# A change to a kernel

A Trainium2 kernel in Tile. Each change is traced through the code before it is run; then its result is given, and at the end why.

## The inputs

From the reference program:

~~~python
D_MODEL = 2048
BATCH = 1
SEQ = 256
DEPTH = 1
N_MEM = 256
EPS = 1e-6
GLA_HEADS = 4
GLA_DV = D_MODEL // 2
GLA_DK = GLA_DV // 2
GLA_HK = GLA_DK // GLA_HEADS
GLA_HV = GLA_DV // GLA_HEADS
GLA_GATE_RANK = 16
GLA_GATE_NORM = 16.0
GLA_CHUNK = 64
POOL_WIDTH = D_MODEL // 2
POOL_WINDOWS = (2, 4, 8, 16)
POOL_GROUPS = len(POOL_WINDOWS)
POOL_GW = POOL_WIDTH // POOL_GROUPS
N_BRANCH = 2
CROSS_HEADS = 4
CROSS_HD = D_MODEL // CROSS_HEADS
D_FF = 256 * ((8 * D_MODEL // 3 + 255) // 256)
CONV_W = 3
OFF_K = GLA_DK
OFF_V = 2 * GLA_DK
OFF_R = OFF_V + GLA_DV
OFF_A = OFF_R + GLA_DV
OFF_P = OFF_A + GLA_GATE_RANK
OFF_G = OFF_P + POOL_WIDTH
D_IN = OFF_G + N_BRANCH * D_MODEL
kernel_name = "gla_pool_gated_hybrid_block"
_drawn_inputs = setup_inputs
def setup_inputs(seed: int = 0) -> dict:
    key = jax.random.key(seed)
    ks = jax.random.split(key, 24)
    L, D = DEPTH, D_MODEL
    nrm = lambda k, shape, fan_in: jax.random.normal(k, shape, jnp.float32) * (fan_in ** -0.5)
    gain = lambda k, shape: 1.0 + 0.02 * jax.random.normal(k, shape, jnp.float32)
    return {
        "x": jax.random.normal(ks[0], (BATCH, SEQ, D), jnp.float32),
        "mem": jax.random.normal(ks[1], (BATCH, N_MEM, D), jnp.float32),
        "g_mix": gain(ks[2], (L, D)),
        "w_in": nrm(ks[3], (L, D, D_IN), D),
        "w_a2": nrm(ks[4], (L, GLA_GATE_RANK, GLA_DK), GLA_GATE_RANK),
        "b_a": 0.1 * jax.random.normal(ks[5], (L, GLA_DK), jnp.float32),
        "g_gla": gain(ks[6], (L, GLA_DV)),
        "w_pool": nrm(ks[7], (L, POOL_GROUPS, POOL_GW, POOL_GW), POOL_GW),
        "pool_scale": gain(ks[8], (L, POOL_WIDTH)),
        "w_branch": nrm(ks[9], (L, GLA_DV + POOL_WIDTH, D), GLA_DV),
        "w_out": nrm(ks[10], (L, D, D), D),
        "g_cross": gain(ks[11], (L, D)),
        "g_mem": gain(ks[12], (L, D)),
        "w_cq": nrm(ks[13], (L, D, D), D),
        "w_ckv": nrm(ks[14], (L, D, 2 * D), D),
        "w_co": nrm(ks[15], (L, D, D), D),
        "g_ffn": gain(ks[16], (L, D)),
        "w_up": nrm(ks[17], (L, D, 2 * D_FF), D),
        "conv_w": nrm(ks[18], (L, CONV_W, 2 * D_FF), CONV_W),
        "conv_b": 0.02 * jax.random.normal(ks[19], (L, 2 * D_FF), jnp.float32),
        "w_down": nrm(ks[20], (L, D_FF, D), D_FF),
        "g_final": gain(ks[21], (D,)),
    }
def setup_inputs(seed=0):
    import zlib
    import numpy as np
    out = dict(_drawn_inputs(seed))
    spreads = {}
    factors = {'g_mix': 3.438,
     'b_a': 4.264,
     'g_gla': 8.0,
     'pool_scale': 6.565,
     'g_cross': 8.0,
     'g_mem': 8.0,
     'g_ffn': 15.7,
     'conv_b': 15.169,
     'g_final': 7.62}
    for name, (base, spread) in spreads.items():
        noise = np.random.default_rng([zlib.crc32(name.encode()), seed]).standard_normal(out[name].shape)
        drawn = base * np.exp(spread * noise) if base else spread * noise
        out[name] = __import__('jax').numpy.asarray(drawn.astype(out[name].dtype))
    for name, factor in factors.items():
        out[name] = (out[name] * factor).astype(out[name].dtype)
    return out
~~~

## The kernel

This version passes the check below.

~~~python
from contextlib import ExitStack
import concourse.bass as bass
import concourse.tile as tile
from concourse import mybir
from concourse._compat import with_exitstack
F32 = mybir.dt.float32
F32R = mybir.dt.float32r
U32 = mybir.dt.uint32
AF = mybir.ActivationFunctionType
ALU = mybir.AluOpType
AX = mybir.AxisListType
P = 128
T = 256
D = 2048
NC = D // P
M = 256
EPS = 1e-6
HEADS = 4
FF_TILES = 44
THIRDS = ((0, 16), (16, 32), (32, 44))
ORDER = []
for _j in range(FF_TILES):
    ORDER.append(("up", _j))
    for _n, (_a, _b) in enumerate(THIRDS):
        if _j == min(_b, FF_TILES - 1):
            ORDER.append(("down", _n))
V_MIX, V_CROSS, V_MEM, V_FFN, V_FINAL = 0, 16, 32, 48, 64
V_BA, V_GLA, V_POOL = 80, 84, 92
V_CB, V_CW = 100, 188
V_ALL = V_CW + 264
WINDOWS = (2, 4, 8, 16)
LEVELS = (1, 2, 4, 8, 16, 32, 64)
N_MASK = 1 + len(LEVELS)
LOOK = 3
class Weights:
    def __init__(self, nc, raw, parts):
        self.nc, self.raw, self.parts = nc, raw, parts
        self.todo, self.made, self.loaded, self.at = [], {}, {}, 0
    def plan(self, aps):
        first = len(self.todo)
        self.todo += aps
        return first
    def load_pieces(self, i, n):
        ap = self.todo[i]
        t = self.raw.tile([P, ap.shape[1]], F32, tag="raw", name=f"raw{i}", padded_shape=[P, 2080])
        self.loaded[i] = t
        step = ap.shape[1] // n
        return [lambda s=slice(j * step, (j + 1) * step): self.nc.sync.dma_start(t[:, s], ap[:, s]) for j in range(n)]
    def load(self, i):
        if i < len(self.todo) and i not in self.loaded:
            self.load_pieces(i, 1)[0]()
    def pieces(self, i, n):
        self.load(i)
        t = self.loaded.pop(i)
        half = t.shape[1] // 2
        out = []
        for h in range(2):
            hi = self.parts.tile([P, half], F32R, tag="wh", name=f"wh{i}_{h}", padded_shape=[P, 1040])
            lo = self.parts.tile([P, half], F32R, tag="wl", name=f"wl{i}_{h}", padded_shape=[P, 1040])
            out.append((hi, lo))
        self.made[i] = out
        step = t.shape[1] // n
        def make(j):
            hi, lo = out[j * step // half]
            at = j * step % half
            src, hi, lo = t[:, j * step : (j + 1) * step], hi[:, at : at + step], lo[:, at : at + step]
            return self.nc.scalar.copy(hi, src), self.nc.vector.tensor_sub(lo, src, hi.bitcast(F32))
        return [lambda j=j: make(j) for j in range(n)]
    def split(self, i):
        if i >= len(self.todo) or i in self.made:
            return
        for make in self.pieces(i, 2):
            make()
    def get(self, i):
        for j in range(i, i + LOOK):
            self.split(j)
        return self.made.pop(i)
class Act:
    def __init__(self, pool, n, name):
        self.tiles = [pool.tile([P, 2, 512], F32R, tag="u", name=f"{name}{i}") for i in range((n + 1) // 2)]
    def both(self, c):
        return self.tiles[c // 2][:, c % 2, :]
    def hi(self, c):
        return self.tiles[c // 2][:, c % 2, 0:T]
    def lo(self, c):
        return self.tiles[c // 2][:, c % 2, T : 2 * T]
@with_exitstack
def block(ctx, tc, xT, memT, vecs, masks, wa2, wpool, w_va, w_in, w_branch, w_out, w_ckv_k, w_ckv_v, w_cq, w_co, w_up, w_down, out):
    nc = tc.nc
    PS = bass.MemoryType.PSUM
    const = ctx.enter_context(tc.tile_pool(name="const", bufs=1))
    raw = ctx.enter_context(tc.tile_pool(name="raw", bufs=2))
    parts = ctx.enter_context(tc.tile_pool(name="parts", bufs=5))
    big = ctx.enter_context(tc.tile_pool(name="big", bufs=30))
    sm = ctx.enter_context(tc.tile_pool(name="sm", bufs=2))
    mm = ctx.enter_context(tc.tile_pool(name="mm", bufs=4, space=PS))
    aux = ctx.enter_context(tc.tile_pool(name="aux", bufs=4, space=PS))
    W = Weights(nc, raw, parts)
    def flat(ap):
        return ap.rearrange("p k m -> p (k m)")
    va0 = W.plan([flat(w_va[h][:, 8 * j : 8 * j + 8, :]) for h in range(HEADS) for j in range(2)])
    in0 = W.plan([flat(w_in[m]) for m in range(56)])
    br0 = W.plan([flat(w_branch[m]) for m in range(NC)])
    out0 = W.plan([flat(w_out[m]) for m in range(NC)])
    ck0 = W.plan([flat(w_ckv_k[m]) for m in range(NC)])
    cv0 = W.plan([flat(w_ckv_v[g][:, 4 * j : 4 * j + 4, :]) for g in range(4) for j in range(4)])
    cq0 = W.plan([flat(w_cq[m]) for m in range(NC)])
    co0 = W.plan([flat(w_co[m]) for m in range(NC)])
    up0, down0 = {}, {}
    for kind, i in ORDER:
        if kind == "up":
            up0[i] = W.plan([flat(w_up[i + g * FF_TILES]) for g in range(2)])
        else:
            a, b = THIRDS[i]
            down0[i] = W.plan([flat(w_down[m][:, a:b, :]) for m in range(NC)])
    x = [big.tile([P, 4, T], F32, tag="u", name=f"x{i}") for i in range(4)]
    def xc(c):
        return x[c // 4][:, c % 4, :]
    vec = const.tile([P, V_ALL], F32, name="vec")
    nc.sync.dma_start(vec[:, 0:V_CB], vecs[:, 0:V_CB])
    def load_x(i):
        nc.sync.dma_start(x[i // 2][:, 2 * (i % 2) : 2 * (i % 2) + 2, :], xT[:, 2 * i : 2 * i + 2, :])
    for i, piece in enumerate(W.load_pieces(va0, 4) + W.load_pieces(va0 + 1, 4)):
        load_x(i)
        piece()
    nc.sync.dma_start(vec[:, V_CB:], vecs[:, V_CB:])
    eps_t = const.tile([P, 1], F32, name="eps_t")
    nc.vector.memset(eps_t, EPS)
    ones = const.tile([P, P], F32, name="ones")
    ident = const.tile([P, P], F32, name="ident")
    nc.vector.memset(ones, 1.0)
    scrap = const.tile([P, 1], F32, name="scrap")
    nc.scalar.activation(scrap, eps_t, AF.Square)
    def col(base, c):
        return vec[:, base + c : base + c + 1]
    pe = {}
    def behind(f, *args):
        with tc.issue_after(pe["last"].ins):
            return f(*args)
    def in_order(made, f):
        with ExitStack() as stack:
            for ins in made or ():
                stack.enter_context(tc.issue_after(ins.ins))
            return f()
    def split_gain(src, act, c, base):
        return (
            nc.scalar.activation(act.hi(c), src, AF.Identity, scale=col(base, c)),
            nc.vector.scalar_tensor_tensor(act.lo(c), src, col(base, c), act.hi(c).bitcast(F32), ALU.mult, ALU.subtract),
        )
    def split_plain(src, act, c):
        nc.scalar.copy(act.hi(c), src)
        nc.vector.tensor_sub(act.lo(c), src, act.hi(c).bitcast(F32))
    class Sum:
        def __init__(self, name, eng=None):
            self.acc = sm.tile([P, T], F32, tag="acc", name=f"acc_{name}", bufs=2)
            self.n, self.name, self.eng = 0, name, eng or nc.vector
        def square(self, src):
            sq = sm.tile([P, T], F32, tag="sq", name=f"sq_{self.name}_{self.n}", bufs=3)
            return sq, nc.scalar.activation(sq, src, AF.Square)
        def add(self, src):
            self.n += 1
            if self.n == 1:
                nc.scalar.activation(self.acc, src, AF.Square)
                return
            sq, a = self.square(src)
            return a, self.eng.tensor_add(self.acc, self.acc, sq)
        def cols(self, extra=None):
            ps = aux.tile([P, 2], F32, tag="aux", name=f"cps_{self.name}")
            for t in range(2):
                s = slice(t * P, (t + 1) * P)
                nc.tensor.matmul(ps[:, t : t + 1], lhsT=self.acc[:, s], rhs=ones[:, 0:1], start=True, stop=extra is None)
                if extra is not None:
                    nc.tensor.matmul(ps[:, t : t + 1], lhsT=extra[:, s], rhs=ones[:, 0:1], start=False, stop=True)
            v, y, z, r = (const.tile([P, 2], F32, name=f"rc{i}_{self.name}") for i in range(4))
            nc.vector.tensor_scalar(v, ps, 1.0 / D, EPS, ALU.mult, ALU.add)
            nc.scalar.activation(y, v, AF.Sqrt)
            nc.vector.reciprocal(y, y)
            nc.vector.tensor_mul(z, y, y)
            nc.vector.scalar_tensor_tensor(z, z, -0.5, v, ALU.mult, ALU.mult)
            nc.vector.scalar_tensor_tensor(r, z, 1.5, y, ALU.add, ALU.mult)
            return r
        def rows(self, rc, keep=True):
            ps = aux.tile([P, T], F32, tag="aux", name=f"rps_{self.name}")
            diag = sm.tile([P, T], F32, tag="sq", name=f"diag_{self.name}", bufs=3)
            for t in range(2):
                s = slice(t * P, (t + 1) * P)
                nc.vector.tensor_scalar(diag[:, s], ident, rc[:, t : t + 1], None, ALU.mult)
            nc.tensor.matmul(ps, lhsT=ones, rhs=diag, start=True, stop=True)
            if not keep:
                return ps
            r = const.tile([P, T], F32, tag="rB", name=f"rB_{self.name}", bufs=2)
            nc.vector.tensor_copy(r, ps)
            return r
    def rsqrt(r, s, scale, n, name):
        t1 = big.tile([P, 2, n], F32, tag="u", name=f"t1_{name}")
        t2 = big.tile([P, n], F32, tag="u", name=f"t2_{name}")
        v, y, z = t1[:, 0, :], t1[:, 1, :], t2
        nc.scalar.activation(y, s, AF.Ln, bias=eps_t, scale=scale)
        nc.vector.tensor_scalar(v, s, scale, EPS, ALU.mult, ALU.add)
        nc.scalar.activation(y, y, AF.Exp, scale=-0.5)
        nc.vector.tensor_mul(z, y, y)
        nc.vector.scalar_tensor_tensor(z, z, -0.5, v, ALU.mult, ALU.mult)
        nc.vector.scalar_tensor_tensor(r, z, 1.5, y, ALU.add, ALU.mult)
    def gemm(unit, act, name, n=NC):
        ps = mm.tile([P, 2 * T], F32, tag="mm", name=f"ps_{name}")
        products(ps, terms(W.get(unit), act, n))
        return ps
    def terms(wps, act, n):
        return [(wps[2 * k // n], k % (n // 2), act, k) for k in range(n)]
    def products(ps, terms, first=True, last=True):
        for i, ((hi, lo), k, act, c) in enumerate(terms):
            f = first and i == 0
            l = last and i == len(terms) - 1
            wh, wl = hi[:, k * P : (k + 1) * P], lo[:, k * P : (k + 1) * P]
            if f:
                nc.tensor.matmul(ps, lhsT=wh, rhs=act.both(c), start=True, stop=l, skip_group_check=True)
            pe["last"] = nc.tensor.matmul(ps[:, 0:T], lhsT=wl, rhs=act.hi(c), start=False, stop=l, skip_group_check=True)
            if not f:
                pe["last"] = nc.tensor.matmul(ps, lhsT=wh, rhs=act.both(c), start=False, stop=l, skip_group_check=True)
    def start_pair(units, act, name, n=NC, between=()):
        wps = [W.get(u) for u in units]
        pss = [mm.tile([P, 2 * T], F32, tag="mm", name=f"ps_{name}{i}") for i in range(2)]
        for half in range(2):
            for i in range(2):
                products(pss[i], terms(wps[i], act, n)[half * n // 2 : (half + 1) * n // 2], first=half == 0, last=half == 1)
                for f in between[2 * half + i : 2 * half + i + 1]:
                    behind(f)
        return pss
    def total(ps, name):
        t = sm.tile([P, T], F32, tag="ev", name=f"ev_{name}", bufs=3)
        nc.scalar.copy(t, ps[:, T : 2 * T])
        u = sm.tile([P, T], F32, tag="eu", name=f"eu_{name}", bufs=3)
        nc.vector.tensor_add(u, ps[:, 0:T], t)
        return u
    h = Act(big, NC, "h")
    ones_ps = aux.tile([P, P], F32, tag="aux", name="warm")
    for i in range(8):
        nc.tensor.matmul(ones_ps, lhsT=ones, rhs=ones, start=True, stop=True)
    s_mix, s_mix2 = Sum("mix"), Sum("mix2", nc.gpsimd)
    first = W.pieces(va0, 4) + W.pieces(va0 + 1, 4)
    made = None
    for i in range(8):
        for c in (2 * i, 2 * i + 1):
            made = in_order(made, lambda: split_gain(xc(c), h, c, V_MIX))
        made = in_order(made, first[i])
    todo = iter(range(NC))
    for i in (2, 3):
        for piece in W.pieces(va0 + i, 2):
            made = in_order(made, piece)
            for n in range((i - 1) * 2):
                in_order(made, lambda: (s_mix, s_mix2)[n % 2].add(xc(next(todo))))
    for c in todo:
        in_order(made, lambda: (s_mix, s_mix2)[c % 2].add(xc(c)))
    def const_loads():
        nc.sync.dma_start(mask, masks[:, 0 : N_MASK * P].rearrange("p (n i) -> p n i", i=P))
        nc.vector.tensor_copy(ident, mask[:, 0, :])
        nc.sync.dma_start(wa, wa2)
        for t in range(16):
            nc.gpsimd.memset(inv_f[:, t : t + 1], 1.0 / (t + 1))
    mask = big.tile([P, N_MASK, P], U32, tag="u", name="mask")
    wa = const.tile([16, 512], F32, name="wa")
    inv_f = const.tile([P, 16], F32, name="inv_f")
    v = [big.tile([P, HEADS, T], F32, tag="u", name=f"v{t}") for t in range(2)]
    a_sb = const.tile([P, 2, 16], F32, name="a_sb")
    va_ps = {}
    def va_unit(hd, j):
        if j == 0:
            va_ps[hd] = [mm.tile([P, 260], F32, tag="mm", name=f"va{hd}_{t}") for t in range(2)]
        wps = W.get(va0 + 2 * hd + j)
        for k in range(8):
            hi, lo = wps[k // 4]
            wh, wl = hi[:, (k % 4) * 260 : (k % 4 + 1) * 260], lo[:, (k % 4) * 260 : (k % 4 + 1) * 260]
            c = 8 * j + k
            for t in range(2):
                ps = va_ps[hd][t]
                xh, xl = h.hi(c)[:, t * P : (t + 1) * P], h.lo(c)[:, t * P : (t + 1) * P]
                nc.tensor.matmul(ps, lhsT=xh, rhs=wh, start=c == 0, stop=False)
                nc.tensor.matmul(ps, lhsT=xh, rhs=wl, start=False, stop=False)
                pe["last"] = nc.tensor.matmul(ps, lhsT=xl, rhs=wh, start=False, stop=c == NC - 1)
    def va_out(hd):
        for t in range(2):
            ps, r = va_ps[hd][t], rc[:, t : t + 1]
            nc.scalar.activation(v[t][:, hd, :], ps[:, 0:T], AF.Identity, scale=r)
            nc.vector.tensor_scalar(a_sb[:, t, 4 * hd : 4 * hd + 4], ps[:, T : T + 4], r, None, ALU.mult)
    for hd in range(HEADS):
        for j in range(2):
            va_unit(hd, j)
            if (hd, j) == (0, 1):
                const_loads()
            if (hd, j) == (1, 0):
                nc.vector.tensor_add(s_mix.acc, s_mix.acc, s_mix2.acc)
                rc = behind(s_mix.cols)
            if (hd, j) == (1, 1):
                va_out(0)
                rB = behind(s_mix.rows, rc)
        if hd:
            va_out(hd)
    rr = [big.tile([P, 4, T], F32, tag="u", name=f"rr{i}") for i in range(2)]
    gates = [big.tile([P, 2, 2, T], F32, tag="u", name=f"g{i}") for i in range(8)]
    kq = [big.tile([P, HEADS, T], F32, tag="u", name=f"kq{i}") for i in range(2)]
    k_t, q_t = kq
    og, op = Act(big, 8, "og"), Act(big, 8, "op")
    gla = {}
    def tile_k(hd):
        u = total(gemm(in0 + hd, h, f"k{hd}"), f"k{hd}")
        nc.vector.tensor_mul(k_t[:, hd, :], u, rB)
    def tile_q(hd):
        u = total(gemm(in0 + 4 + hd, h, f"q{hd}"), f"q{hd}")
        nc.vector.scalar_tensor_tensor(q_t[:, hd, :], u, P ** -0.5, rB, ALU.mult, ALU.mult)
    def tile_r(c):
        u = total(gemm(in0 + 8 + c, h, f"r{c}"), f"r{c}")
        nc.vector.scalar_tensor_tensor(u, u, 0.5, rB, ALU.mult, ALU.mult)
        r_c = rr[c // 4][:, c % 4, :]
        nc.scalar.activation(r_c, u, AF.Tanh)
        nc.vector.scalar_tensor_tensor(r_c, r_c, 1.0, u, ALU.add, ALU.mult)
    def tile_p(g, n):
        if n == 0:
            gla["pt", g] = big.tile([P, 2, 16 + T], F32, tag="u", name=f"pt{g}")
            nc.gpsimd.memset(gla["pt", g][:, :, 0:16], 0.0)
        u = total(gemm(in0 + 40 + 2 * g + n, h, f"p{g}_{n}"), f"p{g}_{n}")
        nc.vector.tensor_mul(gla["pt", g][:, n, 16 : 16 + T], u, rB)
    def tile_gate(m, n):
        u = total(gemm(in0 + (16 if m < 12 else 24) + 2 * m + n, h, f"g{m}_{n}"), f"g{m}_{n}")
        nc.vector.tensor_mul(u, u, rB)
        nc.scalar.activation(gates[m // 2][:, m % 2, n, :], u, AF.Tanh, scale=0.5)
    def decay_1():
        aps = aux.tile([16, T], F32, tag="aux", name="aps")
        for t in range(2):
            nc.tensor.transpose(aps[:, t * P : (t + 1) * P], a_sb[:, t, :], ident)
        gla["aT"] = const.tile([16, T], F32, name="aT")
        nc.vector.tensor_copy(gla["aT"], aps)
    def decay_2():
        gp = big.tile([P, HEADS, T], F32, tag="u", name="gp")
        for hd in range(HEADS):
            gps = aux.tile([P, T], F32, tag="aux", name=f"gps{hd}")
            nc.tensor.matmul(gps, lhsT=wa[:, hd * P : (hd + 1) * P], rhs=gla["aT"], start=True, stop=True)
            nc.vector.tensor_scalar(gp[:, hd, :], gps, col(V_BA, hd), None, ALU.add)
        la = big.tile([P, HEADS, T], F32, tag="u", name="la")
        nc.scalar.activation(la, gp, AF.Abs)
        nc.scalar.activation(la, la, AF.Exp, scale=-1.0)
        nc.scalar.activation(la, la, AF.Ln, bias=1.0)
        nc.vector.scalar_tensor_tensor(la, gp, 0.0, la, ALU.min, ALU.subtract)
        b = big.tile([P, HEADS, T], F32, tag="u", name="b")
        for hd in range(HEADS):
            for n in range(4):
                s = slice(64 * n, 64 * n + 64)
                nc.vector.tensor_tensor_scan(b[:, hd, s], la[:, hd, s], la[:, hd, s], 0.0, ALU.add, ALU.bypass)
        gla["b"] = b
        gla["at"] = big.tile([P, 2, HEADS, P], F32, tag="u", name="at")
        nc.gpsimd.memset(gla["at"], 0.0)
    def level_parts(n):
        s = LEVELS[n]
        b = gla["b"]
        e = big.tile([P, HEADS, T], F32, tag="u", name=f"e{s}")
        bv, ev, qv = (t.rearrange("p h t -> p (h t)").rearrange("p (n s) -> p n s", s=2 * s) for t in (b, e, q_t))
        nb = HEADS * T // (2 * s)
        border = bv[:, :, s - 1 : s]
        if s < 64:
            nc.vector.tensor_sub(ev, bv, border.to_broadcast([P, nb, 2 * s]))
            late = ev[:, :, s : 2 * s]
        else:
            nc.vector.tensor_sub(ev[:, :, 0:s], bv[:, :, 0:s], border.to_broadcast([P, nb, s]))
            late = bv[:, :, s : 2 * s]
        nc.scalar.activation(ev[:, :, 0:s], ev[:, :, 0:s], AF.Exp, scale=-1.0 / 16)
        nc.scalar.activation(ev[:, :, s : 2 * s], late, AF.Exp, scale=1.0 / 16)
        kl = big.tile([P, HEADS, T], F32, tag="u", name=f"kl{s}")
        nc.vector.tensor_mul(kl, k_t, e)
        nc.vector.tensor_mul(ev[:, :, s : 2 * s], ev[:, :, s : 2 * s], qv[:, :, s : 2 * s])
        gla[n] = (kl, ev)
    def level_scores(n):
        s = LEVELS[n]
        kl, ev = gla.pop(n)
        nb = P // (2 * s)
        ps = aux.tile([P, 2, HEADS, 64], F32, tag="aux", name=f"sc{s}")
        for t in range(2):
            for hd in range(HEADS):
                at = (2 * hd + t) * nb
                nc.tensor.matmul(ps[:, t, hd, :], lhsT=kl[:, hd, t * P : (t + 1) * P], rhs=ev[:, at : at + nb, s : 2 * s], start=True, stop=True)
        dst = gla["at"].rearrange("p t h i -> p (t h) i").rearrange("p g (n s) -> p g n s", s=2 * s)[:, :, :, s : 2 * s]
        m = mask[:, n + 1 : n + 2, :].rearrange("p g (n s) -> p g n s", s=2 * s)[:, :, :, s : 2 * s]
        src = ps.rearrange("p t h i -> p (t h) i").rearrange("p g (n s) -> p g n s", s=s)
        nc.vector.copy_predicated(dst, m.to_broadcast([P, 2 * HEADS, nb, s]), src)
    def diagonal():
        for t in range(2):
            ps = aux.tile([P, HEADS, P], F32, tag="aux", name=f"sc0_{t}")
            for hd in range(HEADS):
                s = slice(t * P, (t + 1) * P)
                nc.tensor.matmul(ps[:, hd, :], lhsT=k_t[:, hd, s], rhs=q_t[:, hd, s], start=True, stop=True)
            nc.vector.copy_predicated(gla["at"][:, t], mask[:, 0:1, :].to_broadcast([P, HEADS, P]), ps)
    def far_parts():
        b = gla["b"]
        e = big.tile([P, HEADS, T], F32, tag="u", name="e128")
        def last(n):
            return b[:, :, 64 * n + 63 : 64 * n + 64].to_broadcast([P, HEADS, 64])
        nc.vector.tensor_sub(e[:, :, 0:64], b[:, :, 0:64], last(0))
        nc.vector.tensor_sub(e[:, :, 0:64], e[:, :, 0:64], last(1))
        nc.vector.tensor_sub(e[:, :, 64:128], b[:, :, 64:128], last(1))
        nc.vector.tensor_add(e[:, :, 192:256], b[:, :, 192:256], last(2))
        nc.scalar.activation(e[:, :, 0:P], e[:, :, 0:P], AF.Exp, scale=-1.0 / 16)
        nc.scalar.activation(e[:, :, 128:192], b[:, :, 128:192], AF.Exp, scale=1.0 / 16)
        nc.scalar.activation(e[:, :, 192:256], e[:, :, 192:256], AF.Exp, scale=1.0 / 16)
        nc.vector.tensor_mul(e[:, :, 0:P], k_t[:, :, 0:P], e[:, :, 0:P])
        nc.vector.tensor_mul(e[:, :, P:T], q_t[:, :, P:T], e[:, :, P:T])
        gla["e"] = e
    def far_scores():
        e = gla["e"]
        ps = aux.tile([P, HEADS, P], F32, tag="aux", name="sc_far")
        for hd in range(HEADS):
            nc.tensor.matmul(ps[:, hd, :], lhsT=e[:, hd, 0:P], rhs=e[:, hd, P:T], start=True, stop=True)
        gla["far"] = big.tile([P, HEADS, P], F32, tag="u", name="far")
        nc.vector.tensor_copy(gla["far"], ps)
        gla["o"] = [big.tile([P, 4, T], F32, tag="u", name=f"o{i}") for i in range(2)]
        gla["so"] = big.tile([P, HEADS, T], F32, tag="u", name="so")
    def head_values(hd):
        at, far, o = gla["at"], gla["far"], gla["o"]
        for n in range(2):
            ps = aux.tile([P, T], F32, tag="aux", name=f"ops{hd}_{n}")
            vs = slice(n * P, (n + 1) * P)
            nc.tensor.matmul(ps[:, 0:P], lhsT=v[0][:, hd, vs], rhs=at[:, 0, hd, :], start=True, stop=True)
            nc.tensor.matmul(ps[:, P:T], lhsT=v[0][:, hd, vs], rhs=far[:, hd, :], start=True, stop=False)
            nc.tensor.matmul(ps[:, P:T], lhsT=v[1][:, hd, vs], rhs=at[:, 1, hd, :], start=False, stop=True)
            c = 2 * hd + n
            nc.vector.tensor_copy(o[c // 4][:, c % 4, :], ps)
            if n == 0:
                nc.scalar.activation(gla["so"][:, hd, :], ps, AF.Square)
            else:
                sq = sm.tile([P, T], F32, tag="sq", name=f"osq{hd}", bufs=3)
                nc.scalar.activation(sq, ps, AF.Square)
                nc.vector.tensor_add(gla["so"][:, hd, :], gla["so"][:, hd, :], sq)
    def head_norms():
        so = gla["so"].rearrange("p h t -> p (h t)")
        ro = big.tile([P, HEADS, T], F32, tag="u", name="ro")
        for i in range(2):
            ps = aux.tile([P, 2 * T], F32, tag="aux", name=f"oss{i}")
            nc.tensor.matmul(ps, lhsT=ones, rhs=so[:, 2 * i * T : 2 * (i + 1) * T], start=True, stop=True)
            rsqrt(ro.rearrange("p h t -> p (h t)")[:, 2 * i * T : 2 * (i + 1) * T], ps, 1.0 / T, 2 * T, f"o{i}")
        gla["ro"] = ro
    def gla_out(c):
        o_c, r_c = gla["o"][c // 4][:, c % 4, :], rr[c // 4][:, c % 4, :]
        nc.vector.scalar_tensor_tensor(o_c, o_c, col(V_GLA, c), gla["ro"][:, c // 2, :], ALU.mult, ALU.mult)
        nc.vector.tensor_mul(o_c, o_c, r_c)
        split_plain(o_c, og, c)
    def pool_load():
        gla["wp"] = [big.tile([P, 2, 2, T], F32, tag="u", name=f"wp{i}") for i in range(2)]
        for i in range(2):
            nc.sync.dma_start(gla["wp"][i], wpool[:, 2 * i : 2 * i + 2])
    def pool_sums(g):
        w, pt = WINDOWS[g], gla["pt", g]
        cur, s = pt, 1
        E = 16 + T
        while s < w:
            nxt = big.tile([P, 2, E], F32, tag="u", name=f"ws{g}_{s}")
            lo = 2 * s - 1
            nc.vector.tensor_add(nxt[:, :, lo:E], cur[:, :, lo:E], cur[:, :, lo - s : E - s])
            cur, s = nxt, 2 * s
        pl = big.tile([P, 2, T], F32, tag="u", name=f"pl{g}")
        nc.vector.scalar_tensor_tensor(pl, cur[:, :, 16:E], 1.0 / w, pt[:, :, 16:E], ALU.mult, ALU.subtract)
        head = pl[:, :, 0 : w - 1]
        nc.vector.tensor_mul(head, cur[:, :, 16 : 16 + w - 1], inv_f[:, None, 0 : w - 1].to_broadcast([P, 2, w - 1]))
        nc.vector.tensor_sub(head, head, pt[:, :, 16 : 16 + w - 1])
        gla["pl", g] = pl
    def pool_mix(g):
        wp, pl = gla["wp"], gla["pl", g]
        for n in range(2):
            ps = aux.tile([P, T], F32, tag="aux", name=f"pps{g}_{n}")
            for kk in range(2):
                nc.tensor.matmul(ps, lhsT=wp[g // 2][:, g % 2, kk, n * P : (n + 1) * P], rhs=pl[:, kk, :], start=kk == 0, stop=kk == 1)
            split_gain(ps, op, 2 * g + n, V_POOL)
    main = [lambda i=i: tile_k(i) for i in range(4)] + [lambda i=i: tile_q(i) for i in range(4)]
    main += [lambda i=i: tile_r(i) for i in range(8)]
    gate = [lambda m=m, n=n: tile_gate(m, n) for m in range(NC) for n in range(2)]
    main += gate[:24] + [lambda g=g, n=n: tile_p(g, n) for g in range(4) for n in range(2)] + gate[24:]
    after = {}
    def put(i, f):
        after.setdefault(i, []).append(f)
    put(0, decay_1)
    put(1, decay_2)
    put(8, diagonal)
    for n in range(len(LEVELS)):
        put(7 + 2 * n, lambda n=n: level_parts(n))
        put(10 + 2 * n, lambda n=n: level_scores(n))
    put(21, far_parts)
    put(24, far_scores)
    for hd in range(HEADS):
        put(25 + hd, lambda hd=hd: head_values(hd))
    put(30, head_norms)
    put(38, pool_load)
    for c in range(8):
        put(32 + c, lambda c=c: gla_out(c))
    for g in range(4):
        put(41 + 2 * g, lambda g=g: pool_sums(g))
        put(43 + 2 * g, lambda g=g: pool_mix(g))
    for i, f in enumerate(main):
        f()
        for g in after.get(i, []):
            behind(g)
    mg = Act(big, NC, "mg")
    for m in range(NC):
        wps = W.get(br0 + m)
        ys = []
        for n in (1, 0):
            ps = mm.tile([P, 2 * T], F32, tag="mm", name=f"br{m}_{n}")
            products(ps, [(wps[n], k, og if n == 0 else op, k) for k in range(8)])
            y = total(ps, f"br{m}_{n}")
            nc.vector.scalar_tensor_tensor(y, gates[m // 2][:, m % 2, n, :], 1.0, y, ALU.add, ALU.mult)
            ys.append(y)
        nc.vector.tensor_add(ys[0], ys[0], ys[1])
        nc.scalar.mul(mg.hi(m), ys[0], 0.5)
        nc.vector.scalar_tensor_tensor(mg.lo(m), ys[0], 0.5, mg.hi(m).bitcast(F32), ALU.mult, ALU.subtract)
    def residual(m, ps):
        nc.vector.tensor_add(xc(m), xc(m), ps[:, 0:T])
        nc.vector.tensor_add(xc(m), xc(m), ps[:, T : 2 * T])
    me, h2 = Act(big, NC, "me"), Act(big, NC, "h2")
    s_mem, s_c = Sum("mem", nc.gpsimd), Sum("wo")
    mt = [big.tile([P, 4, M], F32, tag="u", name=f"mt{i}") for i in range(4)]
    for m in range(NC):
        if m % 4 == 0:
            nc.sync.dma_start(mt[m // 4], memT[:, m : m + 4, :])
        residual(m, gemm(out0 + m, mg, f"wo{m}"))
        split_gain(xc(m), h2, m, V_CROSS)
        s_c.add(xc(m))
        split_gain(mt[m // 4][:, m % 4, :], me, m, V_MEM)
        s_mem.add(mt[m // 4][:, m % 4, :])
    kT = [big.tile([P, 4, M], F32, tag="u", name=f"kT{i}") for i in range(4)]
    def key_out(m, ps):
        u = total(ps, f"ck{m}")
        nc.vector.tensor_mul(kT[m // 4][:, m % 4, :], u, rM)
    pss = []
    for m in range(NC):
        ps = gemm(ck0 + m, me, f"ck{m}")
        pss.append(ps)
        if m == 0:
            rMc, rCc = behind(s_mem.cols), behind(s_c.cols)
        if m == 1:
            rM, rC = behind(s_mem.rows, rMc), behind(s_c.rows, rCc)
            for n in range(2):
                key_out(n, pss[n])
        elif m:
            key_out(m, ps)
    vm = [big.tile([P, 2, 512], F32, tag="u", name=f"vm{g}") for g in range(4)]
    for g in range(4):
        acc = [mm.tile([P, 512], F32, tag="mm", name=f"cv{g}_{t}") for t in range(2)]
        for j in range(4):
            wps = W.get(cv0 + 4 * g + j)
            for k in range(4):
                hi, lo = wps[k // 2]
                wh, wl = hi[:, (k % 2) * 512 : (k % 2 + 1) * 512], lo[:, (k % 2) * 512 : (k % 2 + 1) * 512]
                c = 4 * j + k
                for t in range(2):
                    xh, xl = me.hi(c)[:, t * P : (t + 1) * P], me.lo(c)[:, t * P : (t + 1) * P]
                    nc.tensor.matmul(acc[t], lhsT=xh, rhs=wh, start=c == 0, stop=False)
                    nc.tensor.matmul(acc[t], lhsT=xh, rhs=wl, start=False, stop=False)
                    nc.tensor.matmul(acc[t], lhsT=xl, rhs=wh, start=False, stop=c == NC - 1)
        for t in range(2):
            nc.scalar.activation(vm[g][:, t, :], acc[t], AF.Identity, scale=rMc[:, t : t + 1])
    SC = 512 ** -0.5
    oc = Act(big, NC, "oc")
    qa, ka, va, pa, pts = {}, {}, {}, {}, {}
    def query(hd, n):
        if n == 0:
            qa[hd], ka[hd] = Act(big, 4, f"qa{hd}"), Act(big, 4, f"ka{hd}")
        u = total(gemm(cq0 + 4 * hd + n, h2, f"cq{hd}_{n}"), f"cq{hd}_{n}")
        nc.vector.tensor_mul(u, u, rC)
        split_plain(u, qa[hd], n)
        split_plain(kT[hd][:, n, :], ka[hd], n)
    def attend(hd, t):
        if t == 0:
            pa[hd] = [aux.tile([P, T], F32, tag="aux", name=f"pTps{hd}_{j}") for j in range(2)]
        ts = slice(t * P, (t + 1) * P)
        ps = aux.tile([P, M], F32, tag="aux", name=f"cs{hd}_{t}")
        for n in range(4):
            qh, ql = qa[hd].hi(n)[:, ts], qa[hd].lo(n)[:, ts]
            nc.tensor.matmul(ps, lhsT=qh, rhs=ka[hd].hi(n), start=n == 0, stop=False)
            nc.tensor.matmul(ps, lhsT=qh, rhs=ka[hd].lo(n), start=False, stop=False)
            nc.tensor.matmul(ps, lhsT=ql, rhs=ka[hd].hi(n), start=False, stop=n == 3)
        mx = sm.tile([P, 1], F32, tag="mx", name=f"mx{hd}_{t}")
        nc.vector.tensor_reduce(mx, ps, AX.X, ALU.max)
        nc.vector.tensor_scalar(mx, mx, -SC, None, ALU.mult)
        pr = sm.tile([P, M], F32, tag="pr", name=f"pr{hd}_{t}")
        den = sm.tile([P, 1], F32, tag="den", name=f"den{hd}_{t}")
        nc.scalar.activation(pr, ps, AF.Exp, bias=mx, scale=SC, accum_out=den)
        nc.vector.reciprocal(den, den)
        nc.vector.tensor_scalar(pr, pr, den, None, ALU.mult)
        return pr
    def turn(hd, t, pr):
        for j in range(2):
            nc.tensor.transpose(pa[hd][j][:, t * P : (t + 1) * P], pr[:, j * P : (j + 1) * P], ident)
        if t == 1:
            pts[hd] = Act(big, 2, f"pT{hd}")
            for j in range(2):
                split_plain(pa[hd][j], pts[hd], j)
    def split_values(hd):
        vh, vl = (big.tile([P, 2, 512], F32R, tag="u", name=f"v{p}{hd}") for p in "hl")
        nc.scalar.copy(vh, vm[hd])
        nc.vector.tensor_sub(vl, vm[hd], vh.bitcast(F32))
        va[hd] = vh, vl
    def weigh(hd):
        vh, vl = va[hd]
        pT = pts[hd]
        for n in range(4):
            ps = aux.tile([P, T], F32, tag="aux", name=f"co{hd}_{n}")
            ns = slice(n * P, (n + 1) * P)
            for j in range(2):
                nc.tensor.matmul(ps, lhsT=vh[:, j, ns], rhs=pT.hi(j), start=j == 0, stop=False)
                nc.tensor.matmul(ps, lhsT=vh[:, j, ns], rhs=pT.lo(j), start=False, stop=False)
                nc.tensor.matmul(ps, lhsT=vl[:, j, ns], rhs=pT.hi(j), start=False, stop=j == 1)
            split_plain(ps, oc, 4 * hd + n)
    for i in range(16):
        query(i // 4, i % 4)
        hd = i // 4 - 1
        if hd >= 0 and i % 4 == 0:
            prs = [behind(attend, hd, t) for t in range(2)]
            split_values(hd)
        if hd >= 0 and i % 4 == 1:
            for t in range(2):
                behind(turn, hd, t, prs[t])
        if hd >= 0 and i % 4 == 2:
            behind(weigh, hd)
    h3, s_f = Act(big, NC, "h3"), Sum("wc")
    last = []
    def last_attend():
        last.extend(attend(3, t) for t in range(2))
        split_values(3)
    def last_weigh():
        for t in range(2):
            turn(3, t, last[t])
        weigh(3)
    def wc_evac(m, ps):
        residual(m, ps)
        split_gain(xc(m), h3, m, V_FFN)
        s_f.add(xc(m))
    for m, ps in enumerate(start_pair((co0, co0 + 1), oc, "wc", between=(last_attend, last_weigh))):
        wc_evac(m, ps)
    for m in range(2, NC):
        wc_evac(m, gemm(co0 + m, oc, f"wc{m}"))
    def conv(f, ps):
        e = total(ps, f"up{f}")
        ue = sm.tile([P, 2 + T], F32, tag="ue", name=f"ue{f}")
        nc.gpsimd.memset(ue[:, 0:2], 0.0)
        nc.vector.tensor_mul(ue[:, 2 : 2 + T], e, ffn["r"])
        y = sm.tile([P, T], F32, tag=f"cy{f // FF_TILES}", name=f"cy{f}")
        nc.scalar.activation(y, ue[:, 2 : 2 + T], AF.Identity, bias=col(V_CB, f), scale=col(V_CW, 176 + f))
        nc.vector.scalar_tensor_tensor(y, ue[:, 1 : 1 + T], col(V_CW, 88 + f), y, ALU.mult, ALU.add)
        nc.vector.scalar_tensor_tensor(y, ue[:, 0:T], col(V_CW, f), y, ALU.mult, ALU.add)
        return y
    ffn = {}
    ga = [Act(big, b - a, f"ga{n}_") for n, (a, b) in enumerate(THIRDS)]
    y_fin = [big.tile([P, 2, T], F32, tag="u", name=f"y{i}") for i in range(8)]
    def up_pair(j):
        n = [n for n, (a, b) in enumerate(THIRDS) if a <= j < b][0]
        pss = []
        for g in range(2):
            pss.append(gemm(up0[j] + g, h3, f"up{j}_{g}"))
            if j == 0:
                ffn["r"] = behind(s_f.cols) if g == 0 else behind(s_f.rows, ffn["r"])
        ys = [conv(j + g * FF_TILES, pss[g]) for g in range(2)]
        nc.scalar.activation(ys[0], ys[0], AF.Silu)
        nc.vector.tensor_mul(ys[0], ys[0], ys[1])
        split_plain(ys[0], ga[n], j - THIRDS[n][0])
    def down_first(n):
        a, b = THIRDS[n]
        for m in range(NC):
            residual(m, gemm(down0[n] + m, ga[n], f"dn{n}_{m}", b - a))
    for kind, i in ORDER[:-1]:
        if kind == "up":
            up_pair(i)
        else:
            down_first(i)
    def scale_last(m):
        nc.scalar.activation(y_fin[m // 2][:, m % 2, :], xc(m), AF.Identity, scale=col(V_FINAL, m))
    s_z = Sum("fin")
    n_last = THIRDS[-1][1] - THIRDS[-1][0]
    pss = start_pair((down0[2], down0[2] + 1), ga[2], "dl", n_last)
    for m in range(NC):
        residual(m, pss[m] if m < 2 else gemm(down0[2] + m, ga[2], f"dl{m}", n_last))
        if m < NC - 1:
            s_z.add(xc(m))
        else:
            sq, _ = s_z.square(xc(m))
        if m == 1:
            tc.keep_in_program_order(nc.scalar.activation(scrap, eps_t, AF.Sqrt))
        if m < NC - 1:
            scale_last(m)
    rc = s_z.cols(sq)
    scale_last(NC - 1)
    rZ = s_z.rows(rc, keep=False)
    for i in range(8):
        for n in range(2):
            nc.vector.tensor_mul(y_fin[i][:, n, :], y_fin[i][:, n, :], rZ)
        nc.sync.dma_start(out[:, 2 * i : 2 * i + 2, :], y_fin[i])
def kernel(x, mem, g_mix, w_in, w_a2, b_a, g_gla, w_pool, pool_scale, w_branch, w_out, g_cross, g_mem, w_cq, w_ckv, w_co, g_ffn, w_up, conv_w, conv_b, w_down, g_final):
    import numpy as np
    import concourse.bacc as bacc
    from concourse.bass_utils import run_bass_kernel_spmd
    def feat(a):
        return np.ascontiguousarray(a.T.reshape(-1, P, a.shape[0]).transpose(1, 0, 2))
    def tiles(w, n=P):
        k, m = w.shape
        return np.ascontiguousarray(w.reshape(k // P, P, m // n, n).transpose(2, 1, 0, 3))
    def cols(a):
        return a.reshape(-1, P).T
    w_in = w_in[0]
    q0, k0, v0, r0, a0, p0, g0 = 0, 512, 1024, 2048, 3072, 3088, 4112
    va = np.concatenate([np.concatenate([w_in[:, v0 + 256 * i : v0 + 256 * i + 256], w_in[:, a0 + 4 * i : a0 + 4 * i + 4]], axis=1) for i in range(4)], axis=1)
    kq = np.concatenate([w_in[:, k0 : k0 + 512], w_in[:, q0 : q0 + 512], w_in[:, r0 : r0 + 1024]], axis=1)
    gates = w_in[:, g0:].reshape(D, 2, NC, P).transpose(0, 2, 1, 3).reshape(D, 2 * D)
    vecs = np.concatenate([cols(a) for a in (g_mix[0], g_cross[0], g_mem[0], g_ffn[0], g_final, b_a[0], g_gla[0], pool_scale[0], conv_b[0], conv_w[0])], axis=1)
    j, i = np.arange(P)[:, None], np.arange(P)[None, :]
    masks = [j == i] + [(j // (2 * s) == i // (2 * s)) & ((j // s) % 2 == 0) & ((i // s) % 2 == 1) for s in LEVELS]
    masks = np.concatenate(masks, axis=1).astype(np.uint32)
    arrays = {
        "xT": feat(x[0]),
        "memT": feat(mem[0]),
        "vecs": np.ascontiguousarray(vecs),
        "masks": masks,
        "wa2": np.ascontiguousarray(w_a2[0]),
        "wpool": np.ascontiguousarray(w_pool[0].reshape(4, 2, P, 256).transpose(2, 0, 1, 3)),
        "w_va": tiles(va, 260),
        "w_in": tiles(np.concatenate([kq, gates[:, :3072], w_in[:, p0 : p0 + 1024], gates[:, 3072:]], axis=1)),
        "w_branch": tiles(w_branch[0]),
        "w_out": tiles(w_out[0]),
        "w_ckv_k": tiles(w_ckv[0][:, :D]),
        "w_ckv_v": tiles(w_ckv[0][:, D:], 512),
        "w_cq": tiles(w_cq[0]),
        "w_co": tiles(w_co[0]),
        "w_up": tiles(w_up[0]),
        "w_down": tiles(w_down[0]),
    }
    nc = bacc.Bacc("TRN2", target_bir_lowering=False, num_devices=1)
    args = [nc.dram_tensor(k, a.shape, mybir.dt.from_np(a.dtype), kind="ExternalInput").ap() for k, a in arrays.items()]
    o = nc.dram_tensor("out", (P, NC, T), F32, kind="ExternalOutput").ap()
    with tile.TileContext(nc) as tc:
        block(tc, *args, o)
    r = run_bass_kernel_spmd(nc, [arrays], core_ids=[0])
    return np.ascontiguousarray(r.results[0]["out"].transpose(2, 1, 0).reshape(1, T, D))
~~~

## The check

Each version is built for the chip and then run in the instruction-level simulator with its race detector on. The run must end, and the outputs must be finite and agree with the reference within bounds. A version can fail by a data race, a semaphore race, a deadlock, NaN or inf, wrong values, a read of memory that it has not written, or a refusal by the build. The simulator fills memory that was never written with NaN and refuses most reads of bytes that still belong to an earlier tile. Tile gives a tile its slot at its first write; tiles of one tag take their slots in the order in which the code first writes them, while other ready work may be reordered; a deadlock over slots is found when the kernel is built.

## Change 1, to the kernel above

~~~diff
--- before.py
+++ after.py
@@ -89,9 +89,9 @@
     nc = tc.nc
     PS = bass.MemoryType.PSUM
     const = ctx.enter_context(tc.tile_pool(name="const", bufs=1))
-    raw = ctx.enter_context(tc.tile_pool(name="raw", bufs=2))
+    raw = ctx.enter_context(tc.tile_pool(name="raw", bufs=3))
     parts = ctx.enter_context(tc.tile_pool(name="parts", bufs=5))
-    big = ctx.enter_context(tc.tile_pool(name="big", bufs=30))
+    big = ctx.enter_context(tc.tile_pool(name="big", bufs=28))
     sm = ctx.enter_context(tc.tile_pool(name="sm", bufs=2))
     mm = ctx.enter_context(tc.tile_pool(name="mm", bufs=4, space=PS))
     aux = ctx.enter_context(tc.tile_pool(name="aux", bufs=4, space=PS))
@@ -265,7 +265,7 @@
     va_ps = {}
     def va_unit(hd, j):
         if j == 0:
-            va_ps[hd] = [mm.tile([P, 260], F32, tag="mm", name=f"va{hd}_{t}") for t in range(2)]
+            va_ps[hd] = [(aux.tile if hd == 2 else mm.tile)([P, 260], F32, tag="aux" if hd == 2 else "mm", name=f"va{hd}_{t}") for t in range(2)]
         wps = W.get(va0 + 2 * hd + j)
         for k in range(8):
             hi, lo = wps[k // 4]
@@ -287,13 +287,15 @@
             va_unit(hd, j)
             if (hd, j) == (0, 1):
                 const_loads()
-            if (hd, j) == (1, 0):
+            if (hd, j) == (1, 1):
                 nc.vector.tensor_add(s_mix.acc, s_mix.acc, s_mix2.acc)
+            if (hd, j) == (2, 0):
                 rc = behind(s_mix.cols)
-            if (hd, j) == (1, 1):
-                va_out(0)
+                for g in range(2):
+                    va_out(g)
+            if (hd, j) == (3, 0):
                 rB = behind(s_mix.rows, rc)
-        if hd:
+        if hd > 1:
             va_out(hd)
     rr = [big.tile([P, 4, T], F32, tag="u", name=f"rr{i}") for i in range(2)]
     gates = [big.tile([P, 2, 2, T], F32, tag="u", name=f"g{i}") for i in range(8)]
~~~

### Trace

1. The hunks in order.
 - Hunk 1: pool `raw` goes from 2 to 3 buffers. Pool `big`, whose tiles all carry tag "u", goes from 30 to 28.
 - Hunk 2: the accumulators `va2_0` and `va2_1`, each [P, 260] F32, come from `aux` instead of `mm`.
 - Hunk 3: the add of `s_mix2.acc` moves to (1, 1). `s_mix.cols` and `va_out(0)`, `va_out(1)` move to (2, 0), `s_mix.rows` moves to (3, 0), and `if hd` becomes `if hd > 1`.

2. Space. `raw` gains 8320 B and `big` loses 2 × 4096 = 8192 B, so the net is +128 B. Total per partition: const = 1824 (vec) + 32 + 512 + 512 + 32 + 2048 (wa) + 64 + 128 + 1024 (aT) + 640 (five sets of four rc tiles) + 2048 (rB) = 8864. raw = 24960. parts = 2 × 5 × 4160 = 41600. big = 28 × 4096 = 114688. sm = acc 2048 + sq, ev, eu 9216 + mx, den 128 + pr 2048 + ue 2112 + cy 4096 = 19648. The sum is 209760 B. The Trainium skill (SBUF — State Buffer) gives about 208 KiB usable, 212992 B. It fits by about 3 KB.

3. PSUM. [P, 260] F32 is 1040 B, one bank. `mm` 4 + `aux` 4 = 8 banks, unchanged. By hand: `va0` and `va1` take the four `mm` slots. `va2` takes two `aux` slots, then `cps_mix` takes another. Does `va3` get `mm` slots? `va_out(0)` is written after unit (2, 0), before unit (3, 0), and depends on the products of `va0` and on `rc`, which needs `acc` and an `aux` slot. That closes. `rps_mix` at (3, 0) also finds room in `aux`, since `cps_mix` and `warm` are done.

4. Names and values. `rc` is assigned at (2, 0) before `va_out(0)` and `va_out(1)` read it, and `va_out(2)` and `va_out(3)` follow at the ends of their heads. Every head is evacuated once. `rB` is set at (3, 0), before `tile_k(0)`. The add into `s_mix.acc` is written before `cols`. `ones` is set early. The accumulation flags `start=c == 0` and `stop=c == NC - 1` are untouched, and each accumulator has its own bank. These moves close.

5. Third `raw` slot: tiles are still created in `load` order and released after their splits. More slots only relax that order.

6. The `big` pool. Can 28 slots hold every tile live at once? First writes come in code order and a slot returns after the last access. At the start x has 4 and h has 8. h stays until main index 55, since every `gemm(in0 + ...)` reads all of `h`. x stays to the end.
 - Index 1: 12 + mask + v 2 + kq0 + gp + la + b + at = 20.
 - Index 17: 4 + 8 + mask + v 2 + kq 2 + b + at + rr 2 + gates 1 + two levels (4) = 26.
 - Index 20: `gates[1]` is written before `level_scores(5)`, giving 27.
 - Index 21: `far_parts` gives 26, after which b and kq end. Mask ends after `level_scores(6)` at 22.
 - Index 30: x 4, h 8, rr 2, gates 4, o 2, so, ro, t1, t2 = 24.
 - Index 38: x 4, h 8, rr 1, o 1, gates 6, ro, og 3, wp 2, then og's fourth = 27.
 All of these fit.

7. The pool section. After index 39: x 4 + h 8 + gates 6 + og 4 + wp 2 = 24.
 - Index 41: pt0, ws, pl0 bring 27.
 - Index 43: `after[43]` is `[pool_mix(0), pool_sums(1)]`. The mix leaves op 1 and pt1, so 26. `ws1_1` makes 27 and `ws1_2` 28. Then `ws1_1` is released and pl1 makes 28. Exactly full.
 - Index 45: after `pool_mix(1)`, `wp[0]` is finished, so the base is 23. With op 2 and pt2 that is 25 + 1 = 26. `ws2_1` and `ws2_2` make 28, and later ones reuse released slots.
 - Index 46: pt3 is written. With pl2 live that is 23 + 2 + 1 + 1 = 27.
 - Index 47: `pool_mix(2)` writes op's third tile (28) and frees pl2 (27).

8. `pool_sums(3)`, also at index 47, w = 16. Live set: x 4, h 8, gates 6, og 4, wp[1], op 3, pt3 = 27. `ws3_1` takes slot 28. The next trip writes `ws3_2` by `tensor_add(nxt[:, :, lo:E], cur[:, :, lo:E], cur[:, :, lo - s : E - s])` with `cur` = `ws3_1`. It needs a 29th slot, while `ws3_1` is released only after this very instruction.

9. Could another tile end first, by reordering?
 - x is read by the residuals, and gates, og and op by the branch products. All come later, and `mg` is itself a "u" tile queued behind.
 - `wp[1]` waits for `pool_mix(3)`, which needs `pl3`, later in the same chain. pt3 is read by the `pl3` instructions.
 - h ends with the gemm of index 55. `gates[6]`, first written at index 48, is a "u" tile behind `ws3_2`. So the tanh of indices 48, 49 and 50 cannot release their three `eu` tiles. The products of 51 to 54 then hold the four `mm` banks, because `total` cannot write a fourth `u`. Index 55 needs a fifth `mm` slot, so h cannot be released.
 Nothing frees a slot.

10. Cross-check with 30 buffers. The same point needs 29, and `ws3_4`, `ws3_8` and `pl3` each reuse a slot, staying at 29. At index 49 gates 7, wp 1, op 3, pl3, op's fourth, x 4, h 8 and og 4 also make 29. So 30 suffices with one to spare, consistent with the passing version, and 28 is short at both places.

11. Weighing. The head reordering, the `aux` accumulators and the space total close. The slot count fails on every schedule: `ws3_2` waits for a slot that only its own completion, or work behind it, could give back. Tile finds such a cycle when the kernel is built. The forecast is a deadlock over tag "u" of `big`, first met at `pool_sums(3)`.

Verdict before the run: it deadlocks (chance of passing: 3 in 100).

### Result

The version deadlocked.

~~~text
DeadlockException: Deadlock detected!
Tile ue1_9392 (needed by I-9393, InstMemset from kernel.py::641) is waiting for a slot of tag 'ue' of pool 'sm' (bufs=2); all of that tag's slots are held by ue0_9280, ue44_9291.
Tile ws3_2_3495 (needed by I-3496, InstTensorTensor from kernel.py::456) is waiting for a slot of tag 'u' of pool 'big' (bufs=28); all of that tag's slots are held by g0_763, g1_764, g2_765, g3_766, g4_767, g5_768, h0_108, h1_109, h2_110, h3_111, h4_112, h5_113, h6_114, h7_115, og0_773, og1_774, og2_775, og3_776, op0_777, op1_778, op2_779, pt3_3385, wp1_2987, ws3_1_3493, x0_76, x1_77, x2_78, x3_79.
Tile eu_g13_1_3707 (needed by I-3708, InstTensorTensor from kernel.py::233) is waiting for a slot of tag 'eu' of pool 'sm' (bufs=3); all of that tag's slots are held by eu_g12_0_3550, eu_g12_1_3599, eu_g13_0_3658.
Tile ps_g15_1_3858 (needed by I-3869, InstMatmult from kernel.py::216) is waiting for a slot of tag 'mm' of pool 'mm' (bufs=4); all of that tag's slots are held by ps_g13_1_3662, ps_g14_0_3711, ps_g14_1_3760, ps_g15_0_3809.
Tile ev_g15_0_3852 (needed by I-3853, InstTensorCopy from kernel.py::231) is waiting for a slot of tag 'ev' of pool 'sm' (bufs=3); all of that tag's slots are held by ev_g13_1_3705, ev_g14_0_3754, ev_g14_1_3803.
Tile wh65_1_3863 (needed by I-3867, InstTensorCopy from kernel.py::67) is waiting for a slot of tag 'wh' of pool 'parts' (bufs=5); all of that tag's slots are held by wh63_0_3763, wh63_1_3765, wh64_0_3812, wh64_1_3814, wh65_0_3861.
Tile raw68_4029 (needed by I-4030, InstDMACopy from kernel.py::48) is waiting for a slot of tag 'raw' of pool 'raw' (bufs=3); all of that tag's slots are held by raw65_3859, raw66_3915, raw67_3972.
If the tiles on a line above must be live at the same time, raise bufs= for their tag or give some of them another tag.
  line 734, in kernel: with tile.TileContext(nc) as tc:
~~~

## Trying a fix

Step 8 found it: `ws3_2` waits at `bufs=28`, and the message's 28 holders are step 8's 27 tiles plus `ws3_1`. The cut of `big` set it off. Restoring a slot overflows SBUF beside three `raw` buffers, so alternate sums need one small slot of another tag.

~~~diff
--- before.py
+++ after.py
@@ -452,5 +452,8 @@
         E = 16 + T
         while s < w:
-            nxt = big.tile([P, 2, E], F32, tag="u", name=f"ws{g}_{s}")
+            if s in (2, 8):
+                nxt = sm.tile([P, 2, E], F32, tag="ws", name=f"ws{g}_{s}", bufs=1)
+            else:
+                nxt = big.tile([P, 2, E], F32, tag="u", name=f"ws{g}_{s}")
             lo = 2 * s - 1
             nc.vector.tensor_add(nxt[:, :, lo:E], cur[:, :, lo:E], cur[:, :, lo - s : E - s])
~~~

`ws3_1`, `ws3_4` and `pl3` take the last "u" slot in turn; `ws3_2` and `ws3_8` share the new one. Space becomes 209760 + 2176 = 211936 B, under about 212,800. At index 49 `op3` finds 28 held, but the `pps3_1` products can run first and free `wp1` and `pl3`. At m = 14 `me7` likewise waits for `mg`, which the m = 15 product frees. These two waits and the narrow space are the main risks. Chance of passing: 87 in 100.

The patched version passed the check.

The run confirms that one 2176 B slot in `sm` breaks the cycle, that the space fits and that both named waits resolve in the simulator; the patched version was not run on a chip. The patch cures the fault for the check and keeps the whole change. It gives up about two thirds of the spare SBUF and makes `ws1_2`, `ws2_2`, `ws3_2` and `ws3_8` take turns.

## Why change 1 failed

The rule comes from the check's description and the message: one tag's tiles are first written in code order, each needing a free slot, so a cycle closes when all the slots are held and every holder can end only after the waiting first write. At `ws3_2` the source and the destination of one add must be live together, and every other holder ends later or behind it. Before the change, `bufs=30` covered that need of 29 with one slot to spare.

On a chip. The build stops while the instructions are being ordered, so no program exists and nothing reaches a chip.

The trace in hindsight. Steps 7 to 9 decided it, with step 8 naming the exact instruction. Step 9's backlog is borne out by the message: the three `eu` tiles of indices 48 to 50, and `mm` held by the products of 51 to 54.

Step 10's "28 is short at both places" goes too far. At index 49, 29 tiles meet only if `op3` is written before the `pps3_1` products. Those products do not need `op3`, and once they have run `wp1` and `pl3` can go. The patched version keeps 28 slots and passes, so only the first place is a deadlock.

Step 6 walks no further than index 38 and step 9 stops at 55. A like wait comes later, at m = 14, where `me7` needs a slot that the product of m = 15 frees through `mg`.

The patched version keeps the moved `cols`, `rows` and `va_out` and the `aux` accumulators, so steps 3 and 4 are settled for the simulator. Its finished build holds 2176 B more than step 2's total, so that step's fit is settled as well.

To carry over. When a change takes buffers from a pool whose tiles share one tag, walk the first writes in code order and count live tiles at each write, including a ping-pong step where source and destination overlap, and check whether any holder can end without work queued behind that write.
